# A change to a kernel

A Trainium2 kernel in Tile for eight cores. Each change is traced through the code before it is run; then its result is given, and at the end why.

## The inputs

From the reference program:

~~~python
D_MODEL = 1024
BATCH = 1
SEQ = 512
DEPTH = 2
MIX_WIDTH = D_MODEL
CONV_WIDTH = MIX_WIDTH // 2
CONV_GROUPS = 8
CONV_K = 3
RET_HEADS = 4
RET_WIDTH = MIX_WIDTH - CONV_WIDTH
RET_HEAD_DIM = RET_WIDTH // RET_HEADS
CHUNK = 128
D_FF = 4 * D_MODEL
ROPE_BASE = 10000.0
EPS = 1e-6
N_MOD = 6
IN_SIZES = (CONV_WIDTH, CONV_WIDTH, CONV_WIDTH, RET_WIDTH, RET_WIDTH, RET_WIDTH, RET_WIDTH)
IN_COLS = sum(IN_SIZES)
IN_SPLITS = [int(s) for s in np.cumsum(IN_SIZES)[:-1]]
kernel_name = "hybrid_shortconv_retention_adaln_trunk"
_drawn_inputs = setup_float32
def setup_float32(seed: int = 0) -> dict:
    key = jax.random.key(0)
    ks = jax.random.split(key, 14)
    f32 = jnp.float32
    x = jax.random.normal(ks[0], (BATCH, SEQ, D_MODEL), f32)
    c = jax.random.normal(ks[1], (BATCH, D_MODEL), f32)
    norm1_g = 1.0 + 0.05 * jax.random.normal(ks[2], (DEPTH, D_MODEL), f32)
    w_in = jax.random.normal(ks[3], (DEPTH, D_MODEL, IN_COLS), f32) * D_MODEL ** -0.5
    conv_w = jax.random.normal(ks[4], (DEPTH, CONV_K, CONV_WIDTH), f32) * CONV_K ** -0.5
    ret_norm_g = 1.0 + 0.05 * jax.random.normal(ks[5], (DEPTH, RET_WIDTH), f32)
    w_out = jax.random.normal(ks[6], (DEPTH, MIX_WIDTH, D_MODEL), f32) * MIX_WIDTH ** -0.5
    norm2_g = 1.0 + 0.05 * jax.random.normal(ks[7], (DEPTH, D_MODEL), f32)
    w_up = jax.random.normal(ks[8], (DEPTH, D_MODEL, D_FF), f32) * D_MODEL ** -0.5
    w_down = jax.random.normal(ks[9], (DEPTH, D_FF, D_MODEL), f32) * D_FF ** -0.5
    w_ada = jax.random.normal(ks[10], (DEPTH, D_MODEL, N_MOD * D_MODEL), f32) * (0.5 * D_MODEL ** -0.5)
    b_ada = 0.02 * jax.random.normal(ks[11], (DEPTH, N_MOD * D_MODEL), f32)
    final_g = 1.0 + 0.05 * jax.random.normal(ks[12], (D_MODEL,), f32)
    return {"x": x, "c": c, "norm1_g": norm1_g, "w_in": w_in, "conv_w": conv_w,
            "ret_norm_g": ret_norm_g, "w_out": w_out, "norm2_g": norm2_g,
            "w_up": w_up, "w_down": w_down, "w_ada": w_ada, "b_ada": b_ada,
            "final_g": final_g}
def setup_float32(seed=0):
    import zlib
    import numpy as np
    out = dict(_drawn_inputs(seed))
    spreads = {}
    factors = {'ret_norm_g': 5.365}
    for name, (base, spread) in spreads.items():
        noise = np.random.default_rng([zlib.crc32(name.encode()), seed]).standard_normal(out[name].shape)
        drawn = base * np.exp(spread * noise) if base else spread * noise
        out[name] = __import__('jax').numpy.asarray(drawn.astype(out[name].dtype))
    for name, factor in factors.items():
        out[name] = (out[name] * factor).astype(out[name].dtype)
    return out
def setup_inputs():
    return {k: jnp.asarray(v).astype(jnp.bfloat16) for k, v in setup_float32(0).items()}
~~~

## The kernel

This version passes the check below. Parts that the changes do not touch are left out, as marked.

~~~python
import math
import numpy as np
import concourse.bass as bass
from concourse import mybir
BF = mybir.dt.bfloat16
F32 = mybir.dt.float32
ALU = mybir.AluOpType
ACT = mybir.ActivationFunctionType
P = 128
MM = 0.068
D = 1024
# ... lines 12 to 21 stand in the diff
        "w_out": (None, None, CORES),
        "w_up": (None, None, CORES),
        "w_down": (None, CORES, None),
    }
def _tables():
# ... lines 27 to 36 left out
    const = np.concatenate([np.eye(P), rot, cos, sin], 1).astype(ml_dtypes.bfloat16)
    lg = np.log1p(-np.exp2(-5.0 - np.arange(4)))
    j = np.arange(P)[:, None]
    i = np.arange(P)[None, :]
    dec = np.zeros((4, P, 4, P))
# ... lines 42 to 59 stand in the diff
    def slot(self, tag):
        rec = {"tag": tag, "readers": []}
        return rec
    def add(self, eng, dur, fn, deps, prio, alloc=None, reads=()):
        norm = []
        for d in deps:
            if d is None:
                continue
            t, lat = d if isinstance(d, tuple) else (d, None)
            if lat is None:
                lat = self.SAME[eng] if t.eng == eng else (0.22 if t.eng == "ACT" else 0.14)
            norm.append((t, lat))
        t = Task(len(self.tasks), eng, dur, fn, norm, prio, alloc)
        for rec in reads:
            rec["readers"].append(t)
        self.tasks.append(t)
        return t
    def order(self, nbufs):
# ... lines 78 to 83 stand in the diff
        now = {e: 0.0 for e in todo}
        def ready(t):
            at = 0.0
            for d, lat in t.deps:
                if d.end is None:
                    return None
                at = max(at, d.end + lat)
            if t.alloc is not None:
                u = users[t.alloc["tag"]]
                if len(u) >= nbufs[t.alloc["tag"]]:
                    old = u[-nbufs[t.alloc["tag"]]]
                    for r in old["readers"]:
                        if r.end is None:
                            return None
                        at = max(at, r.end + 0.14)
            return at
        while left:
            best = None
            for e, lst in todo.items():
# ... lines 103 to 108 stand in the diff
                        continue
                    st = max(at, now[e])
                    key = (st, at if e == "DMA" else t.prio, t.idx)
                    if pick is None or key < pick[0]:
                        pick = (key, t, st)
                    if e == "SP":
                        break
                if pick is not None and (best is None or pick[2] < best[2]):
# ... lines 117 to 123 stand in the diff
            if not todo[e]:
                del todo[e]
            left -= 1
        return sorted(self.tasks, key=lambda t: (t.start, t.idx))
def kernel(tc, ins, outs):
# ... lines 129 to 132 left out
    const_d = nc.inline_tensor(const_np, name="tab_const")
    dec_d = nc.inline_tensor(dec_np, name="tab_dec")
    role_d = nc.inline_tensor(role_np, name="tab_role")
    x, w_in = ins["x"], ins["w_in"]
    from contextlib import ExitStack
    es = ExitStack()
    with es:
        res = es.enter_context(tc.sbuf_pool(name="res", bufs=1))
        wk = es.enter_context(tc.sbuf_pool(name="wk", bufs=3))
        pp = es.enter_context(tc.psum_pool(name="pp", bufs=8))
        def R(shape, dt, name, tag=None):
            return res.tile(shape, dt, name=name, tag=tag or name)
        def W(shape, dt, tag):
            return wk.tile(shape, dt, name=tag, tag=tag, bufs=BUFS.get(tag, 2))
        def PS(tag, name):
            return pp.tile([P, 512], F32, name=name, tag=tag, bufs=NBUFS[tag])
        def PSB(tag, name):
            return pp.tile([P, 1024], BF, name=name, tag=tag, bufs=NBUFS[tag])
# ... lines 151 to 154 left out
        pid_v = nc.vector.partition_id()
        ones = R([P, P], BF, "ones")
        nc.vector.memset(ones[:], 1.0)
        onesm = R([P, P], BF, "onesm")
# ... lines 159 to 165 stand in the diff
        bpad = R([P, 4, P], BF, "bpad")
        nc.vector.memset(bpad[:], 0.0)
        pbuf = [R([P, 2 + T], BF, f"pbuf{l}") for l in range(2)]
        for l in range(2):
            nc.vector.memset(pbuf[l][:, 0:2], 0.0)
        const = R([P, 1280], BF, "const")
        ident = const[:, 0:128]
# ... lines 173 to 175 left out
        crow = R([8, P], BF, "crow")
        xo = R([P, NC, P], BF, "xo")
        V2 = R([32, P], BF, "V2")
        role = R([P, 2], F32, "role")
        dec = R([P, 4, P], BF, "dec")
        was = [R([P, 8, P], BF, f"was{m}", tag=f"xw{m}") for m in range(2)]
        win = [[R([P, 8, P], BF, f"win0_{m}") for m in range(4)], [None] * 4]
# ... lines 183 to 185 left out
        wdn = [R([P, 4, D], BF, "wdn0"), None]
        wa2 = R([P, 8, 768], BF, "wa2")
        mb = R([P, 8, 4], F32, "mb")
        mc = R([P, 8, 6], F32, "mc")
        yall = [[R([P, 8, P], BF, f"yall{l}_{c}") for c in range(NC)] for l in range(2)]
        h2all = [[R([P, 8, P], BF, f"h2all{l}_{c}") for c in range(NC)] for l in range(2)]
# ... lines 192 to 198 stand in the diff
        VT = R([P, 16], F32, "VT")
        own = {}
        st = {}
        plan = Plan()
# ... lines 203 to 211 stand in the diff
            return (t, 1.0)
# ... lines 213 to 226 stand in the diff
            for q in range(n):
                L["win", l, m] = load(1.46 / n, dma(lambda q=q: win[l][m][:, q * s_:(q + 1) * s_, :], w_in[l][q * s_ * P:(q + 1) * s_ * P, bass.ds(offs[m], P)].rearrange("(k p) c -> p k c", p=P)), deps)
        load_win(0, 0, 2)
# ... lines 230 to 235 stand in the diff
        load(0.01, dma(lambda: V2[7:13, :], ins["conv_w"][:, :, bass.ds(head * 128, P)].rearrange("l k p -> (l k) p")))
        L["vs"] = load(0.05, dma(lambda: role[:], role_d[bass.ds(pid, 1)].rearrange("o p b -> p (o b)")))
        for hh in range(2):
            L["tab"] = load(0.4, dma(lambda hh=hh: const[:, 256 + 512 * hh:768 + 512 * hh], const_d[:, 256 + 512 * hh:768 + 512 * hh]))
# ... lines 240 to 247 left out
        def load_wup(l):
            for k in range(8):
                L["wup", l] = load(0.4, dma(lambda k=k: wup[l][:, k, :], ins["w_up"][l][k * P:(k + 1) * P, :]))
        def load_wdn(l, deps=()):
            for k in range(4):
                for hh in range(2):
# ... lines 254 to 259 stand in the diff
        def bcast(dst, src, pat, dur, deps, prio, kind="repeat"):
            def fn():
                sem = free_sems.pop(0)
                d = dst()
                inc = own["cc"].remote_dma_broadcast_einops(d, src(), remote_sem=sem, **{kind: pat})
                own["cc"].wait_inc(sem, inc, acquire=[d])
# ... lines 266 to 268 left out
        AG = "R p f -> S p R f"
        PE, DVE, ACTE = "PE", "DVE", "ACT"
        add = plan.add
# ... lines 272 to 278 stand in the diff
            sidx[0] += 1
            d = {}
            def f_sq():
                d["sq"] = W([P, P], BF, "sq")
                act(d["sq"][:], src(), ACT.Square)
            t1 = add(ACTE, 0.2, f_sq, dep, prio)
            rec = plan.slot(tag)
# ... lines 286 to 288 left out
            t2 = add(PE, MM, f_mm, [t1], prio, alloc=rec)
# ... lines 290 to 296 left out
        def ln_ms(key, prio, tag="misc"):
# ... lines 298 to 309 left out
        def expo(d, name, dt, scale, dep, prio):
            def fn():
                d[name] = W([P, P], dt, name)
                act(d[name][:], d["ln"][:], ACT.Exp, scale=scale)
            return add(ACTE, 0.2, fn, [dep], prio)
        def rcol(key, prio, tag="misc"):
# ... lines 316 to 328 left out
        d0 = {}
        rx = plan.slot("misc")
        def f():
            d0["px"] = PSB("misc", "px")
            for c in range(NC):
                nc.tensor.transpose(d0["px"][:, c * P:(c + 1) * P], xo[:, c, :], ident)
        t_px = add(PE, 0.45, f, [L["xo"], L["const0"]], 0, alloc=rx)
        t_xres = add(DVE, 0.6, lambda: vec.tensor_copy(xres[:].rearrange("p c t -> p (c t)"), d0["px"][:, 0:512]), [t_px], 0.5, reads=[rx])
        rc_ = plan.slot("misc")
        def f():
            d0["pc"] = PSB("misc", "pc")
            nc.tensor.transpose(d0["pc"][:, 0:8], crow[:], ident[0:8, 0:8])
# ... lines 341 to 343 left out
        def f():
            act(ce[:], d0["pc"][:, 0:8], ACT.Exp, scale=-1.0)
            act(ce[:], ce[:], ACT.Ln, bias=1.0)
# ... lines 347 to 354 stand in the diff
            for m in (1, 0):
                for k in range(8):
                    mm(d0["pa"][:, m:m + 1], was[m][:, k, :], cact[:, k:k + 1], k == 0, k == 7)
# ... lines 358 to 388 stand in the diff
            rec = plan.slot("misc")
            prev = t_cact
            for m in range(nt):
# ... lines 392 to 399 left out
            def f():
                d["src"] = R([P, nt], F32, "src_" + name)
                vec.tensor_copy(d["src"][:], d["ps"][:, 0:nt])
# ... lines 403 to 419 left out
            def f():
                d["pt"] = PSB("misc", "pbt")
                for m in range(4):
                    nc.tensor.transpose(d["pt"][:, m * P:(m + 1) * P], bpad[:, m, :], ident)
# ... lines 424 to 427 left out
        def pick(full, n, name):
            o = R([P, n], F32, name)
            def f():
                vec.tensor_copy(o[:].rearrange("p (m o) -> p m o", o=1), full[:].rearrange("p r m -> p (r m)").rearrange("p (m j) -> p m j", j=8)[:, :, bass.ds(pid_v, 1)])
# ... lines 432 to 458 stand in the diff
        t_ob = add(DVE, 0.1, fpick, [r_mb], 11)
        t_mb = add(DVE, 0.1, lambda: vec.scalar_tensor_tensor(out=a2_0[:], in0=ob[:, 2:3], scalar=1.0, in1=VT[:, 2:3], op0=ALU.add, op1=ALU.mult), [t_ob, t_vt], 11)
        own["g1", 0], own["g2", 0], own["a2", 0] = ob[:, 0:1], ob[:, 3:4], a2_0[:]
# ... lines 462 to 466 left out
        def load_win1(m):
            first = [True]
            for q in range(4):
# ... lines 470 to 476 stand in the diff
        load_wout(1)
        load_wup(1)
        for k in range(4):
            for hh in range(2):
# ... lines 481 to 487 stand in the diff
        oc, fpick = pick(mc, 6, "own_c")
        ac = R([P, 2], F32, "a_1")
        t_oc = add(DVE, 0.1, fpick, [r_mc], P_C)
        def f():
            vec.scalar_tensor_tensor(out=ac[:, 0:1], in0=oc[:, 1:2], scalar=1.0, in1=VT[:, 1:2], op0=ALU.add, op1=ALU.mult)
            vec.scalar_tensor_tensor(out=ac[:, 1:2], in0=oc[:, 4:5], scalar=1.0, in1=VT[:, 3:4], op0=ALU.add, op1=ALU.mult)
        t_mc = add(DVE, 0.2, f, [t_oc, t_vt], P_C)
# ... lines 495 to 503 stand in the diff
        def IN(l, c):
            p = prio_of(l, c, 0)
            d = {}
            st["in", l, c] = d
            rq, rg = plan.slot("in"), plan.slot("in")
            h = h1[l][c]
            lo = l == 0
            got = rcv["h1", l, c]
# ... lines 512 to 520 left out
            def f():
                d["pvg"] = PS("in", "pvg")
                for k in range(8):
                    mm(d["pvg"][:, 128:256], win[l][3][:, k, :], h[:, k, :], k == 0, lo and k == 7)
            t = add(PE, 8 * MM, f, [got, L["win", l, 3]], p + 0.1, alloc=rg)
# ... lines 526 to 532 stand in the diff
                    act(d["qk"][:].rearrange("p a b -> p (a b)"), d["pqk"][:, 0:256], ACT.Copy)
                d["t_qk"] = add(ACTE, 0.27, f, [tq], p + 0.3, reads=[rq])
                def f():
# ... lines 536 to 545 stand in the diff
                t_rms = expo(dl, "rms", BF, 0.5, tl, p)
                t_r = expo(dl, "r", F32, -0.5, tl, p)
                dc, t_rc = rcol(key, p + 0.2)
                br, t_br = own["bin"]
                def f():
                    for m in range(2):
                        mm(d["pqk"][:, m * P:(m + 1) * P], br[:, m, :], dl["rms"][:], False, m == 1)
                tq = add(PE, 2 * MM, f, [tq, t_rms, t_br], p + 0.15)
                def f():
                    mm(d["pvg"][:, 128:256], br[:, 3, :], dl["rms"][:], False, False)
                    mm(d["pvg"][:, 0:128], dl["rms"][:], br[:, 2, :], False, True)
                tv = add(PE, 2 * MM, f, [tv, t_rms, t_br], p + 0.25)
                def f():
                    d["qk"] = W([P, 2, P], BF, "qk")
                    vec.tensor_tensor(out=d["qk"][:], in0=d["pqk"][:, 0:256].rearrange("p (a b) -> p a b", a=2), in1=dl["r"][:].unsqueeze(1).to_broadcast([P, 2, P]), op=ALU.mult)
                d["t_qk"] = add(DVE, 0.34, f, [tq, t_r], p + 0.3, reads=[rq])
                def f():
# ... lines 563 to 572 stand in the diff
            rp = plan.slot("pr")
            def f():
                d["pr"] = PS("pr", "pr")
                mm(d["pr"][:, 0:256], rotm, d["qk"][:].rearrange("p a b -> p (a b)"), True, True)
            t_rot = add(PE, 2 * MM, f, [d["t_qk"]], p, alloc=rp)
            def f():
                d["t1"] = W([P, 2, P], BF, "t1")
                vec.tensor_tensor(out=d["t1"][:], in0=d["qk"][:], in1=cosT[:, c * P:(c + 1) * P].unsqueeze(1).to_broadcast([P, 2, P]), op=ALU.mult)
            t1 = add(DVE, 0.2, f, [d["t_qk"], L["tab"]], p)
            def f():
                d["t2"] = W([P, 2, P], BF, "t2")
                vec.tensor_tensor(out=d["t2"][:], in0=d["pr"][:, 0:256].rearrange("p (a b) -> p a b", a=2), in1=sinT[:, c * P:(c + 1) * P].unsqueeze(1).to_broadcast([P, 2, P]), op=ALU.mult)
            t2 = add(DVE, 0.34, f, [t_rot, L["tab"]], p, reads=[rp])
            def f():
                kr[l][c] = R([P, 2, P], BF, f"qkr{l}_{c}")
                vec.tensor_tensor(out=kr[l][c][:], in0=d["t1"][:], in1=d["t2"][:], op=ALU.add)
# ... lines 589 to 592 left out
            def f():
                d["psc"] = PS("misc", "psc")
                for j in range(c + 1):
                    mm(d["psc"][:, j * P:(j + 1) * P], kr[l][j][:, 1, :], kr[l][c][:, 0, :], True, True)
            t = add(PE, (c + 1) * MM, f, [done["k", l, j] for j in range(c + 1)], p + 0.3, alloc=rsc)
            def f():
                d["sT"] = W([P, 512], BF, "sT")
                vec.tensor_tensor(out=d["sT"][:, 0:n], in0=d["psc"][:, 0:n], in1=dec[:].rearrange("p b i -> p (b i)")[:, 512 - n:512], op=ALU.mult)
            t = add(DVE, 0.07 + 0.133 * (c + 1), f, [t, L["dec"]], p + 0.3, reads=[rsc])
            def f():
                for j in range(c + 1):
                    mm(d["pr"][:, 256:384], vv[l][j][:], d["sT"][:, j * P:(j + 1) * P], j == 0, j == c)
            t_o = add(PE, (c + 1) * MM, f, [t] + [done["v", l, j] for j in range(c + 1)], p + 0.5)
            def f():
                d["osq"] = W([P, P], BF, "osq")
                act(d["osq"][:], d["pr"][:, 256:384], ACT.Square)
            t = add(ACTE, 0.16, f, [t_o], p + 0.5, reads=[rp])
            t_var = add(PE, MM, lambda: mm(d["pr"][:, 384:512], onesm[:], d["osq"][:], True, True), [t], p + 0.6)
            def f():
                d["rstd"] = W([P, P], F32, "rstd")
                act(d["rstd"][:], d["pr"][:, 384:512], ACT.Ln, bias=epst[:, 0:1])
            t = add(ACTE, 0.25, f, [t_var], p + 0.6, reads=[rp])
            t_rstd = add(ACTE, 0.2, lambda: act(d["rstd"][:], d["rstd"][:], ACT.Exp, scale=-0.5), [t], p + 0.6)
            def f():
                d["e"] = W([P, P], F32, "ge")
                act(d["e"][:], d["g"][:], ACT.Exp, scale=-1.0)
            t = add(ACTE, 0.2, f, [d["t_g"]], p + 0.4)
# ... lines 620 to 642 stand in the diff
            t = add(DVE, 0.2, f, [t_o, t_g1], p + 0.6, reads=[rp])
            t = add(DVE, 0.2, lambda: vec.tensor_tensor(out=d["tmp"][:], in0=d["tmp"][:], in1=d["rstd"][:], op=ALU.mult), [t, t_rstd], p + 0.6)
            def f():
                d["y"] = W([P, P], BF, "y")
                vec.tensor_tensor(out=d["y"][:], in0=d["tmp"][:], in1=d["G2"][:], op=ALU.add)
            t = add(DVE, 0.2, f, [t, t_g2], p + 0.6)
            rcv["y", l, c] = bcast(lambda: yall[l][c][:], lambda: d["y"][:], AG, 0.73, [t], p + 0.6)
        def send_x(l, c, key, scale, dst, t, deps, p):
            d = {}
            def f():
                d["hs"] = W([P, P], BF, "hs")
                vec.tensor_scalar(out=d["hs"][:], in0=xres[:, c, :], scalar1=scale, scalar2=None, op0=ALU.mult)
# ... lines 655 to 658 left out
        def OUT(l, c):
            p = prio_of(l, c, 3)
            d = {}
            rec = plan.slot("misc")
            def f():
                d["po"] = PS("misc", "pout")
                for k in range(8):
                    mm(d["po"][:, 0:P], wout[l][:, k, :], yall[l][c][:, k, :], k == 0, k == 7)
# ... lines 667 to 672 stand in the diff
            d = {}
            st["u", l, c] = d
            rec = plan.slot("ff")
            t = None
            for m in range(4):
                def f(m=m):
                    if m == 0:
                        d["pu"] = PS("ff", "pu")
                    for k in range(8):
                        mm(d["pu"][:, m * P:(m + 1) * P], wup[l][:, k, m * P:(m + 1) * P], h2all[l][c][:, k, :], k == 0 and m == 0, False)
# ... lines 683 to 689 stand in the diff
                for m in range(4):
                    mm(d["pu"][:, m * P:(m + 1) * P], br[:, m, :], dl["rms"][:], False, m == 3)
            t = add(PE, 4 * MM, f, [t, t_rms, t_br], p)
            d["t_u"] = []
            for hh in range(2):
                sl = slice(hh * 256, hh * 256 + 256)
# ... lines 696 to 705 left out
        def DN(l, c):
            p = prio_of(l, c, 7)
            d = st["u", l, c]
            td = []
            for hh in range(2):
                rec = plan.slot("ff")
                t = None
                for q in range(2):
                    def f(hh=hh, q=q):
                        if q == 0:
                            d["pd", hh] = PS("ff", "pd")
                        for m in (2 * q, 2 * q + 1):
                            g = hh * 4 + m
# ... lines 719 to 739 stand in the diff
            t = add(DVE, 0.34, f, [rcv["rs", l, c]], p)
            def f():
                d["s2"] = W([P, 2, P], F32, "s2")
                vec.tensor_tensor(out=d["s2"][:], in0=d["s1"][:, 0:2, :], in1=d["s1"][:, 2:4, :], op=ALU.add)
            t = add(DVE, 0.25, f, [t], p)
            def f():
                d["s3"] = W([P, P], F32, "s3")
                vec.tensor_tensor(out=d["s3"][:], in0=d["s2"][:, 0, :], in1=d["s2"][:, 1, :], op=ALU.add)
            t = add(DVE, 0.2, f, [t], p)
# ... lines 749 to 782 stand in the diff
            with tc.manual_schedule():
                for t in tasks:
                    if t.fn is not None:
                        t.fn()
~~~

## The check

Each version is built for the chip and then run in the instruction-level simulator with its race detector on. The run must end, and the outputs must be finite and agree with the reference within bounds. A version can fail by a data race, a semaphore race, a deadlock, NaN or inf, wrong values, a read of memory that it has not written, or a refusal by the build. The simulator fills memory that was never written with NaN and refuses most reads of bytes that still belong to an earlier tile. Tile gives a tile its slot at its first write; tiles of one tag take their slots in the order in which the code first writes them, while other ready work may be reordered; a deadlock over slots is found when the kernel is built.

## Change 1, to the kernel above

~~~diff
--- before.py
+++ after.py
@@ -12,10 +12,11 @@
 T = 512
 NC = 4
 EPS = 1e-6
-BUFS = {"hs": 4, "y": 3, "r": 3, "sq": 4, "row": 4, "r2": 4, "rms": 3, "ln": 3, "rc": 4, "gt": 3, "qk": 3, "G1": 3, "G2": 3}
+BUFS = {"hs": 4, "y": 3, "r": 2, "sq": 3, "row": 3, "xb": 4, "r2": 3, "rms": 3, "ln": 3, "rc": 4, "gt": 3, "qk": 3, "G1": 3, "G2": 3}
 NBUFS = {"in": 2, "pr": 2, "ff": 2, "misc": 2}
 BASE = (10.0, 40.0)
 STEP = 7.0
+MIX = 0.3
 CORES = ("core_a", "core_b", "hbm")
 def input_shard_spec():
     return {
@@ -42,18 +43,19 @@
     for h in range(4):
         for b in range(4):
             diff = 128 * (3 - b) + i - j
-            dec[h, :, b, :] = np.where(diff >= 0, np.exp(lg[h] * np.maximum(diff, 0)), 0.0) * d ** -0.5
+            dec[h, :, b, :] = np.where(diff >= 0, np.exp(lg[h] * np.maximum(diff, 0)), 0.0) * d ** -0.5 / 128.0
     role = np.zeros((8, P, 2), np.float32)
     role[4:, :, 0] = 1.0
     role[:4, :, 1] = 1.0
     return const, dec.astype(ml_dtypes.bfloat16), role
 class Task:
-    __slots__ = ("eng", "dur", "fn", "deps", "prio", "alloc", "start", "end", "idx")
+    __slots__ = ("eng", "dur", "fn", "deps", "prio", "alloc", "at", "start", "end", "idx")
     def __init__(self, idx, eng, dur, fn, deps, prio, alloc):
         self.idx, self.eng, self.dur, self.fn, self.deps, self.prio, self.alloc = idx, eng, dur, fn, deps, prio, alloc
         self.start = self.end = None
+        self.at = prio
 class Plan:
-    SAME = {"PE": 0.0, "DVE": 0.12, "ACT": 0.15, "POOL": 0.05, "SP": 0.0, "DMA": 0.0}
+    SAME = {"PE": 0.0, "DVE": 0.12, "ACT": 0.15, "POOL": 0.05, "SP": 0.0, "DMA": 0.0, "CLOCK": 0.0}
     def __init__(self):
         self.tasks = []
         self.slots = {}
@@ -78,6 +80,15 @@
         free = {}
         users = {tag: [] for tag in nbufs}
         todo = {}
+        succ = {}
+        for t in self.tasks:
+            for dep, lat in t.deps:
+                succ.setdefault(dep, []).append((t, lat))
+        tail = {}
+        for t in reversed(self.tasks):
+            tail[t] = t.dur + max([lat + tail[n] for n, lat in succ.get(t, [])], default=0.0)
+        for t in self.tasks:
+            t.prio = MIX * t.prio - (1.0 - MIX) * tail[t]
         for t in self.tasks:
             todo.setdefault(t.eng, []).append(t)
         left = len(self.tasks)
@@ -103,6 +114,8 @@
                 pick = None
                 for t in lst:
                     at = ready(t)
+                    if e == "CLOCK":
+                        at = t.at
                     if at is None:
                         if e == "SP":
                             break
@@ -117,7 +130,7 @@
                     best = (e, pick[1], pick[2])
             e, t, st = best
             t.start, t.end = st, st + t.dur
-            now[e] = t.end
+            now[e] = t.end if e != "CLOCK" else 0.0
             if t.alloc is not None:
                 users[t.alloc["tag"]].append(t.alloc)
             todo[e].remove(t)
@@ -159,7 +172,7 @@
         nc.vector.memset(onesm[:], 1.0 / 128.0)
         epst = R([P, 1], F32, "epst")
         nc.vector.memset(epst[:], EPS)
-        stat = R([P, 20 * P], BF, "stat")
+        stat = R([P, 16 * P], BF, "stat")
         nc.vector.memset(stat[:], 0.0)
         zrow = R([P, 1280], BF, "zrow")
         nc.gpsimd.memset(zrow[:], 0.0)
@@ -192,7 +205,8 @@
         rs = [[R([P, 8, P], BF, f"rs{l}_{c}") for c in range(NC)] for l in range(2)]
         h1 = [[R([P, 8, P], BF, f"h1_{l}_{c}") for c in range(NC)] for l in range(2)]
         fin = [R([P, 8, P], BF, f"fin{c}") for c in range(NC)]
-        shared = [mb[:], mc[:], stat[:]]
+        ssall = [R([P, 8, 1], F32, f"ssall{c}") for c in range(NC)]
+        shared = [mb[:], mc[:], stat[:]] + [t[:] for t in ssall]
         for group in (*yall, *h2all, *rs, *h1, fin):
             shared += [t[:] for t in group]
         xres = R([P, NC, P], F32, "xres")
@@ -203,9 +217,21 @@
         free_sems = []
         own_cols = bass.ds(pid * 128, P)
         loads = []
+        pace = [0.0, 0.0]
+        last_pe = [None]
+        gate_info = mybir.DependencyInfo(mybir.DependencyClass.Sync, mybir.DependencyReason.DATA)
         def load(dur, fn, deps=()):
             if len(loads) >= 8:
                 deps = (*deps, (loads[-8], 0.9))
+            if pace[1]:
+                pace[0] += pace[1]
+                gate = plan.add("CLOCK", 0.0, None, [], pace[0])
+                deps = (*deps, gate)
+                plain = fn
+                def fn():
+                    inst = plain()
+                    if last_pe[0] is not None:
+                        tc.add_manual_dep(inst.ins, last_pe[0].ins.name, gate_info, reason="paces the weight loads")
             q = plan.add("SP", 0.46, fn, deps, 0)
             t = plan.add("DMA", dur, None, [(q, 0.7)], 0)
             loads.append(t)
@@ -213,14 +239,20 @@
         def dma(dst, src):
             return lambda: nc.sync.dma_start(out=dst(), in_=src)
         L = {}
-        L["const0"] = load(0.18, dma(lambda: const[:, 0:256], const_d[:, 0:256]))
-        L["crow"] = load(0.02, dma(lambda: crow[:], ins["c"][0].rearrange("(k p) -> k p", p=P)))
+        V1 = R([32, P], BF, "V1")
+        wa_v = ins["w_ada"][0].rearrange("(k p) (m c) -> p k m c", p=P, m=6)
+        def load_a(dur, fn):
+            q = plan.add("ACT", 0.06, fn, [], -100)
+            return (plan.add("DMA", dur, None, [(q, 1.2)], 0), 1.0)
+        def dma_a(dst, src):
+            return lambda: nc.scalar.dma_start(out=dst(), in_=src)
         L["xo"] = load(0.73, dma(lambda: xo[:], x[0, :, own_cols].rearrange("(n p) d -> p n d", p=P)))
-        wa_v = ins["w_ada"][0].rearrange("(k p) (m c) -> p k m c", p=P, m=6)
+        L["const0"] = load_a(0.18, dma_a(lambda: const[:, 0:256], const_d[:, 0:256]))
+        L["crow"] = load_a(0.02, dma_a(lambda: crow[:], ins["c"][0].rearrange("(k p) -> k p", p=P)))
         for m in (1, 0):
             L["was", m] = load(1.46, dma(lambda m=m: was[m][:], wa_v[:, :, m, own_cols]))
-        load(0.01, dma(lambda: V2[0:2, :], ins["norm1_g"][:, own_cols]))
-        L["v0"] = load(0.01, dma(lambda: V2[13:15, :], ins["b_ada"][0].rearrange("(m c) -> m c", m=6)[0:2, own_cols]))
+        load(0.01, dma(lambda: V1[0:1, :], ins["norm1_g"][0:1, own_cols]))
+        L["v0"] = load(0.01, dma(lambda: V1[1:3, :], ins["b_ada"][0].rearrange("(m c) -> m c", m=6)[0:2, own_cols]))
         offs = [pid * 128 + 512 + hi * 512, pid * 128 + 1024 + hi * 512, pid * 128 + 2048, pid * 128 + hi * 2560]
         def load_win(l, m, n, deps=()):
             s_ = 8 // n
@@ -230,6 +262,7 @@
         load_win(0, 1, 2)
         load_win(0, 3, 2)
         load_win(0, 2, 2)
+        load(0.01, dma(lambda: V2[0:2, :], ins["norm1_g"][:, own_cols]))
         load(0.01, dma(lambda: V2[2:4, :], ins["norm2_g"][:, own_cols]))
         load(0.01, dma(lambda: V2[4:5, :], ins["final_g"][own_cols].rearrange("(o p) -> o p", o=1)))
         load(0.01, dma(lambda: V2[5:7, :], ins["ret_norm_g"][:, bass.ds(head * 128, P)]))
@@ -254,6 +287,7 @@
                     L["wdn", l] = load(0.4, dma(lambda k=k, hh=hh: wdn[l][:, k, 512 * hh:512 * hh + 512], ins["w_down"][l][k * P:(k + 1) * P, 512 * hh:512 * hh + 512]), deps)
         load_wout(0)
         load_wup(0)
+        pace[0], pace[1] = 20.0, 0.75
         load_wdn(0)
         for k in range(8):
             L["wa2"] = load(0.6, dma(lambda k=k: wa2[:, k, :], ins["w_ada"][1][k * P:(k + 1) * P, bass.ds(pid * 768, 768)]))
@@ -272,7 +306,7 @@
         act = nc.scalar.activation
         vec = nc.vector
         def mm(o, lhsT, rhs, start, stop):
-            nc.tensor.matmul(o, lhsT, rhs, start=start, stop=stop)
+            last_pe[0] = nc.tensor.matmul(o, lhsT, rhs, start=start, stop=stop)
         sidx = [0]
         def stats(key, src, dep, prio, tag="misc"):
             i = sidx[0]
@@ -347,8 +381,31 @@
             act(ce[:], ce[:], ACT.Exp, scale=-1.0)
         t_ce = add(ACTE, 0.6, f, [t_pc], 0, reads=[rc_])
         t_cact = add(DVE, 0.1, lambda: vec.tensor_tensor(out=cact[:], in0=d0["pc"][:, 0:8], in1=ce[:], op=ALU.mult), [t_ce], 0, reads=[rc_])
-        for c in range(NC):
-            stats(("s1", 0, c), lambda c=c: xres[:, c, :], [t_xres], c + 1, tag="ff")
+        def f():
+            d0["sq"] = R([P, 512], BF, "sq0")
+            act(d0["sq"][:], d0["px"][:, 0:512], ACT.Square)
+        t = add(ACTE, 0.48, f, [t_px], 0.1, reads=[rx])
+        rs0 = plan.slot("ff")
+        def f():
+            d0["ps0"] = PS("ff", "ps0")
+            mm(d0["ps0"][:], ones[:], d0["sq"][:], True, True)
+        t = add(PE, 0.43, f, [t], 0.1, alloc=rs0)
+        def f():
+            d0["row"] = R([1, 512], BF, "row0")
+            act(d0["row"][:], d0["ps0"][0:1, :], ACT.Copy)
+        t = add(ACTE, 0.48, f, [t], 0.1, reads=[rs0])
+        got0 = bcast(lambda: stat[0:8, 0:512], lambda: d0["row"][:], "R p f -> S (R p) f", 0.02, [t], 0.1)
+        sidx[0] = 4
+        rs1 = plan.slot("ff")
+        def f():
+            d0["ps1"] = PS("ff", "ps1")
+            mm(d0["ps1"][:], ones[:], stat[:, 0:512], True, True)
+        t = add(PE, 0.43, f, [got0], 0.1, alloc=rs1)
+        def f():
+            d0["ln"] = R([P, 512], F32, "ln0")
+            act(d0["ln"][:], d0["ps1"][:], ACT.Ln, bias=epst[:, 0:1], scale=1.0 / D)
+        t = add(ACTE, 0.48, f, [t], 0.1, reads=[rs1])
+        t_r0 = add(ACTE, 0.5, lambda: act(d0["ln"][:], d0["ln"][:], ACT.Exp, scale=-0.5), [t], 0.1)
         ra = plan.slot("misc")
         def f():
             d0["pa"] = PS("misc", "pa")
@@ -358,31 +415,36 @@
         t_pa = add(PE, 0.45, f, [t_cact, L["was", 0], L["was", 1]], 0.2, alloc=ra)
         rv = plan.slot("in")
         def f():
-            d0["pv"] = PSB("in", "pv")
-            nc.tensor.transpose(d0["pv"][:, 0:15], V2[0:15, :], ident[0:15, 0:15])
-        t_pv = add(PE, 0.1, f, [L["vs"], L["v0"]], 0.1, alloc=rv)
+            d0["pv1"] = PSB("in", "pv1")
+            nc.tensor.transpose(d0["pv1"][:, 0:3], V1[0:3, :], ident[0:3, 0:3])
+        t_pv = add(PE, 0.1, f, [L["v0"], L["const0"]], 0.1, alloc=rv)
         vs = R([P, 4], F32, "vs")
         a1 = R([P, 1], F32, "a1_0")
         def f():
-            vec.tensor_copy(vs[:, 0:2], d0["pv"][:, 13:15])
+            vec.tensor_copy(vs[:, 0:2], d0["pv1"][:, 1:3])
             vec.tensor_tensor(out=vs[:, 2:4], in0=d0["pa"][:, 0:2], in1=vs[:, 0:2], op=ALU.add)
-            vec.scalar_tensor_tensor(out=a1[:], in0=vs[:, 3:4], scalar=1.0, in1=d0["pv"][:, 0:1], op0=ALU.add, op1=ALU.mult)
+            vec.scalar_tensor_tensor(out=a1[:], in0=vs[:, 3:4], scalar=1.0, in1=d0["pv1"][:, 0:1], op0=ALU.add, op1=ALU.mult)
         t_a1 = add(DVE, 0.4, f, [t_pa, t_pv], 0.1, reads=[ra, rv])
+        rv2 = plan.slot("misc")
+        def f():
+            d0["pv"] = PSB("misc", "pv")
+            nc.tensor.transpose(d0["pv"][:, 0:13], V2[0:13, :], ident[0:13, 0:13])
+        t_pv2 = add(PE, 0.1, f, [L["vs"], t_pa], 3, alloc=rv2)
         def f():
             pv = d0["pv"]
             vec.tensor_copy(VT[:, 0:5], pv[:, 0:5])
             vec.tensor_scalar(out=VT[:, 5:7], in0=pv[:, 5:7], scalar1=role[:, 0:1], scalar2=None, op0=ALU.mult)
             vec.tensor_scalar(out=VT[:, 7:13], in0=pv[:, 7:13], scalar1=role[:, 1:2], scalar2=None, op0=ALU.mult)
-        t_vt = add(DVE, 0.35, f, [t_pv, L["vs"]], 2, reads=[rv])
+        t_vt = add(DVE, 0.35, f, [t_pv2, L["vs"]], 3, reads=[rv2])
         rcv = {}
         for c in range(NC):
-            d, t = ln_ms(("s1", 0, c), c + 2, tag="ff")
-            t = expo(d, "r", F32, -0.5, t, c + 2)
+            d = {}
             def f(c=c, d=d):
-                vec.scalar_tensor_tensor(out=d["r"][:], in0=xres[:, c, :], scalar=a1[:], in1=d["r"][:], op0=ALU.mult, op1=ALU.mult)
+                rr = d0["ln"][:, c * P:(c + 1) * P]
+                vec.scalar_tensor_tensor(out=rr, in0=xres[:, c, :], scalar=a1[:], in1=rr, op0=ALU.mult, op1=ALU.mult)
                 d["hs"] = W([P, P], BF, "hs")
-                vec.tensor_scalar(out=d["hs"][:], in0=d["r"][:], scalar1=vs[:, 2:3], scalar2=None, op0=ALU.add)
-            t = add(DVE, 0.55, f, [t, t_a1], c + 2)
+                vec.tensor_scalar(out=d["hs"][:], in0=rr, scalar1=vs[:, 2:3], scalar2=None, op0=ALU.add)
+            t = add(DVE, 0.55, f, [t_r0, t_a1, t_xres], c + 2)
             rcv["h1", 0, c] = bcast(lambda c=c: h1[0][c][:], lambda d=d: d["hs"][:], AG, 0.73, [t], c + 2)
         def gemv(dst, wt, nt, boff, name, wdep, prio):
             d = {}
@@ -432,27 +494,8 @@
             return o, f
         def up_tiles(l):
             return [wup[l][:, :, m * P:(m + 1) * P] for m in range(4)]
-        def center_v(l, deps, prio):
-            s_ = R([P, 8], F32, f"wvs{l}")
-            wc = R([P, 8, P], BF, f"wvc{l}")
-            d = {}
-            def f1():
-                vec.tensor_reduce(out=s_[:], in_=win[l][2][:], axis=mybir.AxisListType.X, op=ALU.add)
-            t = add(DVE, 1.2, f1, deps, prio)
-            def f2():
-                vec.tensor_scalar(out=s_[:], in0=s_[:], scalar1=1.0 / P, scalar2=None, op0=ALU.mult)
-            t = add(DVE, 0.07, f2, [t], prio)
-            for hh in range(2):
-                def f3(hh=hh):
-                    sl = slice(4 * hh, 4 * hh + 4)
-                    vec.tensor_tensor(out=wc[:, sl, :], in0=win[l][2][:, sl, :], in1=s_[:, sl].unsqueeze(2).to_broadcast([P, 4, P]), op=ALU.subtract)
-                    if hh == 1:
-                        win[l][2] = wc
-                t = add(DVE, 0.6, f3, [t], prio)
-            return t
         def prio_of(l, c, off):
             return BASE[l] + STEP * c + off
-        t_wc = [center_v(0, [L["win", 0, 2]], 3), None]
         r_mb, t_gb = gemv(lambda: mb[:], wa1, 4, 0, "mb", L["wa1"], 11)
         ob, fpick = pick(mb, 4, "own_b")
         a2_0 = R([P, 1], F32, "a2_0")
@@ -470,7 +513,7 @@
                 def f(q=q):
                     if q == 0:
                         alloc_win1(m)
-                    nc.sync.dma_start(out=win[1][m][:, 2 * q:2 * q + 2, :], in_=w_in[1][2 * q * P:(2 * q + 2) * P, bass.ds(offs[m], P)].rearrange("(k p) c -> p k c", p=P))
+                    return nc.sync.dma_start(out=win[1][m][:, 2 * q:2 * q + 2, :], in_=w_in[1][2 * q * P:(2 * q + 2) * P, bass.ds(offs[m], P)].rearrange("(k p) c -> p k c", p=P))
                 L["win", 1, m] = load(0.37, f, [t_pa])
         for m in (2, 0, 1, 3):
             load_win1(m)
@@ -481,7 +524,7 @@
                 def f(k=k, hh=hh):
                     if k == 0 and hh == 0:
                         alloc_wdn1()
-                    nc.sync.dma_start(out=wdn[1][:, k, 512 * hh:512 * hh + 512], in_=ins["w_down"][1][k * P:(k + 1) * P, 512 * hh:512 * hh + 512])
+                    return nc.sync.dma_start(out=wdn[1][:, k, 512 * hh:512 * hh + 512], in_=ins["w_down"][1][k * P:(k + 1) * P, 512 * hh:512 * hh + 512])
                 L["wdn", 1] = load(0.4, f, [t_gb])
         P_C = 22
         r_mc, t_gc = gemv(lambda: mc[:], wa2, 6, 512, "mc", L["wa2"], P_C)
@@ -495,9 +538,20 @@
         own["g1", 1], own["g2", 1] = oc[:, 2:3], oc[:, 5:6]
         own["a1", 1], own["a2", 1] = ac[:, 0:1], ac[:, 1:2]
         t_mod = [t_mb, t_mc]
-        t_wc[1] = center_v(1, [L["win", 1, 2]], P_C + 2)
-        own["bin"] = bias_row(lambda: win[1], lambda: mc[:].rearrange("p r m -> p (r m)")[:, 0:8], "in1", [r_mc, t_wc[1], L["win", 1, 0], L["win", 1, 1], L["win", 1, 3]], P_C + 3)
+        own["bin"] = bias_row(lambda: win[1], lambda: mc[:].rearrange("p r m -> p (r m)")[:, 0:8], "in1", [r_mc, L["win", 1, 2], L["win", 1, 0], L["win", 1, 1], L["win", 1, 3]], P_C + 3)
         own["bup", 1] = bias_row(lambda: up_tiles(1), lambda: mc[:].rearrange("p r m -> p (r m)")[:, 24:32], "up1", [r_mc, L["wup", 1]], P_C + 12)
+        rowt = R([P, 2, P], F32, "rowt")
+        dg = R([P, 2, P], BF, "dg")
+        def f():
+            vec.tensor_scalar(out=dg[:, 0, :], in0=ident, scalar1=own["g2", 1], scalar2=None, op0=ALU.mult)
+            vec.tensor_scalar(out=dg[:, 1, :], in0=ident, scalar1=VT[:, 4:5], scalar2=None, op0=ALU.mult)
+        t = add(DVE, 0.3, f, [t_mc, t_vt], P_C + 20)
+        rr_ = plan.slot("misc")
+        def f():
+            d0["prow"] = PS("misc", "prow")
+            mm(d0["prow"][:, 0:256], ones[:], dg[:].rearrange("p a b -> p (a b)"), True, True)
+        t = add(PE, 0.14, f, [t], P_C + 20, alloc=rr_)
+        own["rowt"] = add(ACTE, 0.27, lambda: act(rowt[:].rearrange("p a b -> p (a b)"), d0["prow"][:, 0:256], ACT.Copy), [t], P_C + 20, reads=[rr_])
         kr = [[None] * NC for _ in range(2)]
         vv = [[None] * NC for _ in range(2)]
         done = {}
@@ -526,7 +580,7 @@
             def f():
                 for k in range(8):
                     mm(d["pvg"][:, 0:128], h[:, k, :], win[l][2][:, k, :], k == 0 and lo, lo and k == 7)
-            tv = add(PE, 8 * MM, f, [got, t, t_wc[l]], p + 0.2)
+            tv = add(PE, 8 * MM, f, [got, t, L["win", l, 2]], p + 0.2)
             if lo:
                 def f():
                     d["qk"] = W([P, 2, P], BF, "qk")
@@ -536,10 +590,6 @@
                     d["g"] = W([P, P], BF, "gt")
                     act(d["g"][:], d["pvg"][:, 128:256], ACT.Copy)
                 d["t_g"] = add(ACTE, 0.16, f, [t], p + 0.5, reads=[rg])
-                def f():
-                    vv[l][c] = R([P, P], BF, f"v{l}_{c}")
-                    vec.tensor_copy(vv[l][c][:], d["pvg"][:, 0:128])
-                done["v", l, c] = add(DVE, 0.2, f, [tv], p + 1, reads=[rg])
             else:
                 key = ("s1", 1, c)
                 dl, tl = ln_ms(key, p)
@@ -563,10 +613,16 @@
                     d["g"] = W([P, P], BF, "gt")
                     vec.tensor_tensor(out=d["g"][:], in0=d["pvg"][:, 128:256], in1=dl["r"][:], op=ALU.mult)
                 d["t_g"] = add(DVE, 0.2, f, [tv, t_r], p + 0.5, reads=[rg])
-                def f():
-                    vv[l][c] = R([P, P], BF, f"v{l}_{c}")
-                    act(vv[l][c][:], d["pvg"][:, 0:128], ACT.Copy, scale=dc["rc"][:, 0:1])
-                done["v", l, c] = add(ACTE, 0.16, f, [tv, t_rc], p + 1, reads=[rg])
+            def f():
+                d["vr"] = W([P, P], BF, "vr")
+                d["vm"] = W([P, 1], F32, "vm")
+                sc = 1.0 if lo else dc["rc"][:, 0:1]
+                act(d["vr"][:], d["pvg"][:, 0:128], ACT.Copy, scale=sc, accum_out=d["vm"][:])
+            t = add(ACTE, 0.25, f, [tv, None if lo else t_rc], p + 1, reads=[rg])
+            def f():
+                vv[l][c] = R([P, P], BF, f"v{l}_{c}")
+                vec.tensor_scalar(out=vv[l][c][:], in0=d["vr"][:], scalar1=128.0, scalar2=d["vm"][:, 0:1], op0=ALU.mult, op1=ALU.subtract)
+            done["v", l, c] = add(DVE, 0.13, f, [t], p + 1)
         def RA(l, c):
             p = prio_of(l, c, 1)
             d = st["in", l, c]
@@ -620,23 +676,24 @@
             t = add(ACTE, 0.2, lambda: act(d["e"][:], d["e"][:], ACT.Ln, bias=1.0), [t], p + 0.4)
             t = add(ACTE, 0.2, lambda: act(d["e"][:], d["e"][:], ACT.Exp, scale=-1.0), [t], p + 0.4)
             def f():
-                d["G1"] = W([P, P], F32, "G1")
+                d["G1"] = W([P, P], BF, "G1")
                 vec.scalar_tensor_tensor(out=d["G1"][:], in0=d["g"][:], scalar=VT[:, 5 + l:6 + l], in1=d["e"][:], op0=ALU.mult, op1=ALU.mult)
             t_g1 = add(DVE, 0.26, f, [t, t_vt], p + 0.4)
             pb = pbuf[l]
             w0 = 7 + 3 * l
-            t = add(DVE, 0.135, lambda: vec.tensor_tensor(out=pb[:, 2 + c * P:2 + (c + 1) * P], in0=d["qk"][:, 0, :], in1=d["qk"][:, 1, :], op=ALU.mult), [d["t_qk"]], p + 0.45)
+            pool = nc.gpsimd
+            t = add("POOL", 0.4, lambda: pool.tensor_tensor(out=pb[:, 2 + c * P:2 + (c + 1) * P], in0=d["qk"][:, 0, :], in1=d["qk"][:, 1, :], op=ALU.mult), [d["t_qk"]], p + 0.45)
             done["pb", l, c] = t
             def f():
-                d["cv"] = W([P, P], F32, "cv")
+                d["cv"] = W([P, P], BF, "cv")
                 vec.tensor_scalar(out=d["cv"][:], in0=pb[:, c * P:c * P + P], scalar1=VT[:, w0:w0 + 1], scalar2=None, op0=ALU.mult)
-            t = add(DVE, 0.2, f, [t, t_vt, done.get(("pb", l, c - 1))], p + 0.45)
+            t = add(DVE, 0.13, f, [t, t_vt, done.get(("pb", l, c - 1))], p + 0.45)
             for kk in (1, 2):
-                t = add(DVE, 0.26, lambda kk=kk: vec.scalar_tensor_tensor(out=d["cv"][:], in0=pb[:, c * P + kk:c * P + kk + P], scalar=VT[:, w0 + kk:w0 + kk + 1], in1=d["cv"][:], op0=ALU.mult, op1=ALU.add), [t], p + 0.45)
-            def f():
-                d["G2"] = W([P, P], F32, "G2")
-                vec.tensor_tensor(out=d["G2"][:], in0=d["g"][:], in1=d["cv"][:], op=ALU.mult)
-            t_g2 = add(DVE, 0.2, f, [t, d["t_g"]], p + 0.45)
+                t = add(DVE, 0.2, lambda kk=kk: vec.scalar_tensor_tensor(out=d["cv"][:], in0=pb[:, c * P + kk:c * P + kk + P], scalar=VT[:, w0 + kk:w0 + kk + 1], in1=d["cv"][:], op0=ALU.mult, op1=ALU.add), [t], p + 0.45)
+            def f():
+                d["G2"] = W([P, P], BF, "G2")
+                pool.tensor_tensor(out=d["G2"][:], in0=d["g"][:], in1=d["cv"][:], op=ALU.mult)
+            t_g2 = add("POOL", 0.4, f, [t, d["t_g"]], p + 0.45)
             def f():
                 d["tmp"] = W([P, P], F32, "otmp")
                 vec.tensor_tensor(out=d["tmp"][:], in0=d["pr"][:, 256:384], in1=d["G1"][:], op=ALU.mult)
@@ -667,6 +724,20 @@
             t = add(PE, 8 * MM, f, [rcv["y", l, c], L["wout", l]], p, alloc=rec)
             t = add(DVE, 0.26, lambda: vec.scalar_tensor_tensor(out=xres[:, c, :], in0=d["po"][:, 0:P], scalar=own["g1", l], in1=xres[:, c, :], op0=ALU.mult, op1=ALU.add), [t, t_mod[l], done.get(("x", c))], p, reads=[rec])
             done["x", c] = t
+            if l == 1:
+                def f():
+                    d["xb"] = W([P, P], BF, "xb")
+                    act(d["xb"][:], xres[:, c, :], ACT.Copy)
+                t2 = add(ACTE, 0.2, f, [t], p + 8)
+                rx2 = plan.slot("misc")
+                def f():
+                    d["px"] = PSB("misc", "pxt")
+                    nc.tensor.transpose(d["px"][:, 0:P], d["xb"][:], ident)
+                t2 = add(PE, MM, f, [t2], p + 8, alloc=rx2)
+                def f():
+                    st["xt", c] = R([P, P], F32, f"xt{c}")
+                    act(st["xt", c][:], d["px"][:, 0:P], ACT.Copy)
+                done["xt", c] = add(ACTE, 0.16, f, [t2], p + 8, reads=[rx2])
             rcv["h2", l, c], _ = send_x(l, c, "s2", own["a2", l], lambda: h2all[l][c][:], t, [], p)
         def UP(l, c):
             p = prio_of(l, c, 5)
@@ -683,7 +754,20 @@
                 t = add(PE, 8 * MM, f, [t, rcv["h2", l, c], L["wup", l]], p, alloc=rec if m == 0 else None)
             dl, tl = ln_ms(("s2", l, c), p)
             t_rms = expo(dl, "rms", BF, 0.5, tl, p)
-            d["t_r2"] = expo(dl, "r2", F32, -1.0, tl, p + 3)
+            if l == 0:
+                d["t_r2"] = expo(dl, "r2", F32, -1.0, tl, p + 3)
+            else:
+                i2, r_, _ = st["stat", ("s2", l, c)]
+                rcc = plan.slot("misc")
+                def f():
+                    d["pc2"] = PS("misc", "pcol")
+                    mm(d["pc2"][:, 0:1], stat[:, i2 * P:(i2 + 1) * P], ones[:, 0:1], True, True)
+                t_ = add(PE, 0.05, f, [r_], p + 3, alloc=rcc)
+                def f():
+                    d["r2c"] = W([P, 1], F32, "r2c")
+                    act(d["r2c"][:], d["pc2"][:, 0:1], ACT.Ln, bias=epst[:, 0:1], scale=1.0 / D)
+                    act(d["r2c"][:], d["r2c"][:], ACT.Exp, scale=-1.0)
+                d["t_r2"] = add(ACTE, 0.5, f, [t_], p + 3, reads=[rcc])
             d["dl"] = dl
             br, t_br = own["bup", l]
             def f():
@@ -719,21 +803,22 @@
                             for k in range(4):
                                 mm(d["pd", hh][:, m * P:(m + 1) * P], wdn[l][:, k, g * P:(g + 1) * P], d["u2"][:, k * P:(k + 1) * P], k == 0, k == 3)
                     t = add(PE, 8 * MM, f, [t, *d["t_u"], L["wdn", l]], p, alloc=rec if q == 0 else None)
-                def f(hh=hh):
-                    if hh == 0:
+                if hh == 0:
+                    def f():
                         d["part"] = W([P, 8, P], BF, "part")
-                    dst = d["part"][:, hh * 4:hh * 4 + 4, :].rearrange("p a b -> p (a b)")
-                    if hh == 0:
-                        vec.tensor_copy(dst, d["pd", hh][:])
-                    else:
-                        act(dst, d["pd", hh][:], ACT.Copy)
-                td.append(add(DVE if hh == 0 else ACTE, 0.6 if hh == 0 else 0.48, f, [t], p, reads=[rec]))
+                        act(d["part"][:, 0:4, :].rearrange("p a b -> p (a b)"), d["pd", 0][:], ACT.Copy)
+                    td.append(add(ACTE, 0.48, f, [t], p, reads=[rec]))
+                else:
+                    td.append(add(DVE, 0.33, lambda: vec.tensor_copy(d["part"][:, 4:6, :].rearrange("p a b -> p (a b)"), d["pd", 1][:, 0:256]), [t], p, reads=[rec]))
+                    td.append(add(ACTE, 0.27, lambda: act(d["part"][:, 6:8, :].rearrange("p a b -> p (a b)"), d["pd", 1][:, 256:512], ACT.Copy), [t], p, reads=[rec]))
             rcv["rs", l, c] = bcast(lambda: rs[l][c][:], lambda: d["part"][:], "R P S F -> S P R F", 0.73, td, p, kind="rearrange")
         def RS(l, c):
             p = prio_of(l, c, 9)
             d = st["u", l, c]
             r = rs[l][c]
             dl = d["dl"]
+            if l == 1:
+                return LAST(c, d, r, p)
             def f():
                 d["s1"] = W([P, 4, P], BF, "s1")
                 vec.tensor_tensor(out=d["s1"][:], in0=r[:, 0:4, :], in1=r[:, 4:8, :], op=ALU.add)
@@ -749,34 +834,48 @@
             t = add(DVE, 0.26, lambda: vec.scalar_tensor_tensor(out=d["s3"][:], in0=d["s3"][:], scalar=own["g2", l], in1=dl["r2"][:], op0=ALU.mult, op1=ALU.mult), [t, d["t_r2"], t_mod[l]], p)
             t = add(DVE, 0.2, lambda: vec.tensor_tensor(out=xres[:, c, :], in0=d["s3"][:], in1=xres[:, c, :], op=ALU.add), [t], p)
             done["x", c] = t
-            if l == 0:
-                rcv["h1", 1, c], _ = send_x(1, c, "s1", own["a1", 1], lambda: h1[1][c][:], t, [t_mod[1]], p)
-                return
-            def f():
-                d["hs"] = W([P, P], BF, "hs")
-                vec.tensor_scalar(out=d["hs"][:], in0=xres[:, c, :], scalar1=VT[:, 4:5], scalar2=None, op0=ALU.mult)
-            t2 = add(DVE, 0.2, f, [t], p)
+            rcv["h1", 1, c], _ = send_x(1, c, "s1", own["a1", 1], lambda: h1[1][c][:], t, [t_mod[1]], p)
+        def LAST(c, d, r, p):
             rec = plan.slot("misc")
             def f():
-                d["pf"] = PSB("misc", "pf")
-                nc.tensor.transpose(d["pf"][:, 0:P], d["hs"][:], ident)
-            t2 = add(PE, MM, f, [t2], p, alloc=rec)
-            def f():
-                d["ft"] = W([P, P], BF, "ft")
-                vec.tensor_copy(d["ft"][:], d["pf"][:, 0:P])
-            t2 = add(DVE, 0.2, f, [t2], p, reads=[rec])
-            got = bcast(lambda: fin[c][:], lambda: d["ft"][:], AG, 0.73, [t2], p)
-            stats(("fin", 2, c), lambda: xres[:, c, :], [t], p)
-            dc, t3 = rcol(("fin", 2, c), p)
+                d["pz"] = PS("misc", "pz")
+                for k in range(8):
+                    mm(d["pz"][:, 0:P], r[:, k, :], ident, k == 0, k == 7)
+            t = add(PE, 8 * MM, f, [rcv["rs", 1, c]], p, alloc=rec)
+            def f():
+                d["z"] = W([P, P], F32, "z")
+                vec.scalar_tensor_tensor(out=d["z"][:], in0=d["pz"][:, 0:P], scalar=d["r2c"][:, 0:1], in1=rowt[:, 0, :], op0=ALU.mult, op1=ALU.mult)
+            t = add(DVE, 0.26, f, [t, d["t_r2"], own["rowt"]], p, reads=[rec])
+            t = add(DVE, 0.2, lambda: vec.tensor_tensor(out=d["z"][:], in0=d["z"][:], in1=st["xt", c][:], op=ALU.add), [t, done["xt", c]], p)
+            def f():
+                d["zs"] = W([P, P], BF, "zs")
+                d["ss"] = W([P, 1], F32, "ss")
+                act(d["zs"][:], d["z"][:], ACT.Square, accum_out=d["ss"][:])
+            ts = add(ACTE, 0.3, f, [t], p)
+            def f():
+                d["xg"] = W([P, P], BF, "xg")
+                vec.tensor_tensor(out=d["xg"][:], in0=d["z"][:], in1=rowt[:, 1, :], op=ALU.mult)
+            tg = add(DVE, 0.2, f, [t, own["rowt"]], p)
+            got = bcast(lambda: fin[c][:], lambda: d["xg"][:], AG, 0.73, [tg], p)
+            gots = bcast(lambda: ssall[c][:], lambda: d["ss"][:], AG, 0.02, [ts], p)
+            def f():
+                d["rc"] = W([P, 1], F32, "rcf")
+                vec.tensor_reduce(out=d["rc"][:], in_=ssall[c][:].rearrange("p r o -> p (r o)"), axis=mybir.AxisListType.X, op=ALU.add)
+            t = add(DVE, 0.08, f, [gots], p)
+            def f():
+                act(d["rc"][:], d["rc"][:], ACT.Ln, bias=epst[:, 0:1], scale=1.0 / D)
+                act(d["rc"][:], d["rc"][:], ACT.Exp, scale=-0.5)
+            t = add(ACTE, 0.4, f, [t], p)
             ot = fin[c][:].rearrange("p r f -> p (r f)")
-            t4 = add(DVE, 0.6, lambda: vec.tensor_scalar(out=ot, in0=ot, scalar1=dc["rc"][:, 0:1], scalar2=None, op0=ALU.mult), [got, t3], p)
-            add("SP", 0.46, lambda: nc.sync.dma_start(out=out[0, c * P:(c + 1) * P, :], in_=ot), [t4], p)
+            t1 = add(DVE, 0.35, lambda: vec.tensor_scalar(out=ot[:, 0:640], in0=ot[:, 0:640], scalar1=d["rc"][:, 0:1], scalar2=None, op0=ALU.mult), [got, t], p)
+            t2 = add(ACTE, 0.4, lambda: act(ot[:, 640:1024], ot[:, 640:1024], ACT.Copy, scale=d["rc"][:, 0:1]), [got, t], p)
+            add("SP", 0.46, lambda: nc.sync.dma_start(out=out[0, c * P:(c + 1) * P, :], in_=ot), [t1, t2], p)
         for l in range(2):
             for stage in (IN, RA, OUT, UP, DN, RS):
                 for c in range(NC):
                     stage(l, c)
         tasks = plan.order(NBUFS)
-        nsem = 2 + 9 * NC + 5 * NC
+        nsem = 2 + 9 * NC + 1 + 4 * NC
         with tc.collective(replica_groups=G, shared_outs=shared, sems=nsem) as cc:
             own["cc"] = cc
             free_sems.extend(cc.sems)
~~~

### Trace

1. Hunks in order.
- Constants: `r` 3→2, `sq` 4→3, `row` 4→3, `r2` 4→3, new `xb` 4, `MIX`.
- `dec` is divided by 128.
- Planner: `at`, a CLOCK engine, tail-based priority.
- `stat` 20·P→16·P; `ssall` is new and shared.
- Loads: `pace`, manual dependencies, ACT-queue loads, `V1`.
- Layer-0 norm is batched over 512 columns; `pv` is split in two.
- `center_v` is removed; v is centred after projection.
- `rowt`/`dg` are added, and part of RA moves to GpSimd in BF.
- OUT adds `xt`, UP adds `r2c`, DN splits its evacuation, `LAST` replaces the final norm.
- `nsem` changes.

2. Does the planner still terminate and keep producers first? `tail` walks `reversed(self.tasks)` and reads `tail[n]` for successors. A dependency is always an earlier task object, so successors are already done. `t.at` keeps the unmodified time because it is set in the constructor. A CLOCK task has no deps, `ready` returns 0.0 and `at = t.at`. `now` stays 0.0, so gates fire at 20.75, 21.5 and so on. The final sort by start still puts each task after its deps.

3. Paced loads call `inst = plain()` and then use `inst.ins`. Do all closures return an instruction? `dma` returns its `dma_start`; the `load_win1` and layer-1 `wdn` bodies gained `return`. The body of `load_wout` is left out. The dependency names `last_pe[0]`, a matmul already emitted, and the dict is set on each `mm`. The DMA waits on an earlier matmul, so this edge points backwards in program order and adds no cycle by itself.

4. Semaphores. Broadcasts: mb and mc 2; `got0` 1; layer-0 h1 4; y 8; h2 8; layer-1 h1 4; rs 8; `fin` 4; `ssall` 4; stats 12 (s2 of both layers, s1 of layer 1). The sum is 55. `nsem = 2 + 36 + 1 + 16` is 55. Each broadcast pops its own semaphore.

5. `stat` columns: the batched row fills columns 0:512, indices 0..3. `sidx[0] = 4`, then 12 calls use 4..15, ending at 16·P. Rows 8..127 are zero from `nc.vector.memset(stat[:], 0.0)`, so the ones-matmul sums only the eight ranks. N = 512 fp32 is exactly one 2 KiB bank, which the Trainium skill's PSUM page allows for a single matmul.

6. Layer-0 norm values: `ln0` becomes (ms+eps)^-0.5, replicated over partitions. Each chunk multiplies its slice by xres and a1 and then adds the shift. `t_xres` and `t_r0` are deps. `V1` rows are norm1, shift, scale; row 0 and rows 1:3 are loaded, and the transpose reads 0:3. `vs[:, 0:2]` takes columns 1:3, matching `pa` columns 0 (shift) and 1 (scale). V2 rows 0:13 come from five loads (0:2, 2:4, 4:5, 5:7, 7:13), and rows 13:15 are no longer read. Each Vector instruction has at most one PSUM tensor input.

7. Centring: `vr` is the projection (times rc in layer 1), `vm` its row sum in F32, and vv = 128·vr − vm = 128(v − mean). `dec` carries 1/128, so the attention output keeps its scale and the variance epsilon keeps its meaning. The layer-1 bias enters PSUM before the copy and is centred with it. `tv` now depends on `L["win", l, 2]`, and `bias_row` names all four tiles.

8. GpSimd: `pb` and `G2` use `qk`, `g`, `cv`, all SBUF BF tiles, so the no-PSUM rule is kept. Vector reads of `pb` follow the POOL task in deps and get a semaphore from the framework.

9. Final path. `rs[1][c][:, k, :]` is [feature, token] from rank k; as lhsT against `ident` it yields [token, feature], summed over eight. `rowt[:, 0]` is ones times diag(g2), so each partition holds the g2 row; `rowt[:, 1]` holds `VT[:, 4:5]`, final_g. `r2c` is stat columns times `ones[:, 0:1]`, i.e. [token, 1], then Ln and Exp(−1): 1/ms, as `r2` was. `xt` is the transpose of xres after OUT, and layer 1 no longer writes xres later. The squared sum goes F32 through `ssall`, [P,8,1], filled by eight ranks before `tensor_reduce`. Vector scales 0:640 and Scalar 640:1024, so the regions are disjoint and the store depends on both. These values agree with the old algorithm up to bf16 rounding.

10. DN: the `part` tile is created inside the hh = 0 ACT closure, while hh = 1 closures index `d["part"]` without a dep on it. Could hh = 1 come first in the sort? Its last eight matmuls come after those of hh = 0, whose tail is longer and index lower, and take 8·0.068 = 0.54 µs. An inversion needs ACT occupied past that. It is unlikely, though the order cannot be computed from the printed parts. The two readers of the hh = 1 bank are on different engines; the framework serialises same-bank pairs.

11. SBUF slots are not modelled by `order`. `r2c` has the default of 2 slots for 4 chunks. Can the c = 2 write stand ahead of ACT work that the c = 0 reader needs? The c = 0 reader sits in LAST, behind `rcv["rs", 1, 0]` and thus behind the ACT copies of DN(1,0). If ACT held `r2c` c = 2 before those, the wait would be circular.
- Weighted priorities before tails: pcol c = 2 has 0.3·(40+14+5+3) = 18.6; DN(1,0) has 0.3·47 = 14.1.
- DN also has the longer tail, by its matmuls and the rs exchange, so it precedes on any contended engine.
- An inversion needs a PE idle gap after the c = 2 statistics arrive and before DN(1,0) is ready. Chunks carry roughly 7 µs of matmuls each and UP tasks fill gaps, so this is possible but not shown.

12. Layer-0 `r2`: 3 slots, 4 tiles. The c = 3 write would have to precede DN(0,0), three chunks apart: 0.3·39 = 11.7 against 0.3·17 = 5.1, with DN's tail again longer. `r` with 2 slots is now used only in layer 1; its readers need rms and r of the same chunk, which come earlier on ACT. `vr`, `vm`, `z`, `ss`, `xg` have readers shortly after the write, and `xb` has one slot per chunk.

13. PSUM slots: `rs0`, `rs1`, `rv`, `rv2`, `rr_`, `rx2`, `rcc` and the LAST slot each have their last readers in `reads=`. The square reads `px` and is listed under `rx`. Space: the additions (`ln0`, `sq0`, `row0`, `xt`, `rowt`, `xb`, `z` and small tiles) are about 11 KiB, and the removals (`wvc` twice, 1 KiB of `stat`, narrower G1/G2/cv, fewer slots) are about 9 KiB. The total cannot be formed.

14. Weighing: semaphore count, statistics columns, scaling, shapes and operand placement all close. What stays open is schedule-dependent: a slot cycle on `r2c` (D) first, then the `part` order. Neither is certain. The riskiest new access is the centred v, closed by the `/ 128.0` in `dec`. The forecast is that the version is more likely to pass, with deadlock as the main alternative.

Verdict before the run: it passes the check (chance of passing: 69 in 100).

### Result

The version passed the check.

## Why change 1 passed

A near version deadlocked:

~~~text
concourse.bass_interp.DeadlockException: Deadlock detected!
Tile xb_2031 (needed by I-2032, InstActivation from kernel.py::730) is waiting for a slot of tag 'xb' (without tag= or offset=, a tile's tag is its name) of pool 'wk' (bufs=2); all of that tag's slots are held by xb_1834, xb_1934.
If the tiles on a line above must be live at the same time, raise bufs= for their tag or give some of them another tag.
Core 0, ins I-2049, InstActivation from kernel.py::341 deadlocked waiting for instruction I-2032, InstActivation from kernel.py::730 to start in instruction I-2049
[cut]
~~~

From that version to this one:

~~~diff
--- before.py
+++ after.py
@@ -13,5 +13,5 @@
 NC = 4
 EPS = 1e-6
-BUFS = {"hs": 4, "y": 3, "r": 2, "sq": 4, "row": 4, "r2": 3, "rms": 3, "ln": 3, "rc": 4, "gt": 3, "qk": 3, "G1": 3, "G2": 3}
+BUFS = {"hs": 4, "y": 3, "r": 2, "sq": 3, "row": 3, "xb": 4, "r2": 3, "rms": 3, "ln": 3, "rc": 4, "gt": 3, "qk": 3, "G1": 3, "G2": 3}
 NBUFS = {"in": 2, "pr": 2, "ff": 2, "misc": 2}
 BASE = (10.0, 40.0)
~~~

The place closest to breaking is the new tile `d["xb"] = W([P, P], BF, "xb")`, written once for each of four chunks in OUT at layer 1. `W` takes its slots from `BUFS.get(tag, 2)`. A chunk's slot is freed only when its reader, the transpose into `pxt`, has run.

In the near version "xb" is missing from `BUFS`, so the tag had 2 slots. The message says so: `xb_2031` waits for a slot of tag 'xb' (bufs=2), held by `xb_1834` and `xb_1934`. An Activation instruction, I-2049, waits in turn for I-2032 to start. `order` checks only the PSUM tags in `NBUFS`; it knows nothing of `wk` slots. It can therefore place an `xb` copy that has no free slot on ACT ahead of ACT work on which an earlier transpose depends. That the transposes were held through a "misc" bank or through PE work behind ACT is likely; the message does not print that part of the cycle.

`"xb": 4` gives each of the four chunks its own slot, so this tag never waits. The same edit cuts `sq` and `row` from 4 to 3, and the build accepted that too. The deciding rule, that a tile takes a slot of its tag at its first write, is stated under "The check"; the number of slots comes from the code's `BUFS.get(tag, 2)` and the message.

On a chip. No chip run of this version is shown, and a pass in the simulator leaves that open.

The trace in hindsight. The forecast was right. The deciding fact, "`xb` has one slot per chunk", is half a line of step 12; the trace put its main slot doubt on `r2c`. The pass settles `r2c` (step 11), `r2` (step 12) and the `part` order (step 10): none of them broke the build or the run.

The recounts hold: 55 semaphores (step 4), `stat` indices 4..15 (step 5), 18.6 against 14.1 (step 11), 11.7 against 5.1 (step 12). Step 3 leaves `load_wout` open because its body is left out. Step 13's estimates of about 11 and 9 KiB are rough and rest partly on left-out allocations. Steps 10 to 12 argue from likely schedules, not from a computed order. Step 3 calls the holder of the last matmul a dict; `last_pe = [None]` is a list, and its argument does not turn on that.

To carry over. When a change adds a tile under a new tag to a kernel ordered by its own planner, check how many slots the tag gets by default and whether the planner models that pool; one slot for each tile written removes the wait.
